# A change to a kernel

A Trainium2 kernel in raw Bass. Each change is traced through the code before it is run; then its result is given, and at the end why.

## The inputs

From the reference program:

~~~python
D_MODEL = 1024
BATCH = 1
SEQ = 512
DEPTH = 1
HEAD_DIM = 64
MIX_WIDTH = D_MODEL
ATTN_WIDTH = MIX_WIDTH // 2
FOURIER_WIDTH = MIX_WIDTH - ATTN_WIDTH
N_FOURIER_GROUPS = FOURIER_WIDTH // HEAD_DIM
N_Q_HEADS = ATTN_WIDTH // HEAD_DIM
Q_PER_KV = 4
N_KV_HEADS = N_Q_HEADS // Q_PER_KV
KV_WIDTH = N_KV_HEADS * HEAD_DIM
IN_PROJ_WIDTH = FOURIER_WIDTH + ATTN_WIDTH + 2 * KV_WIDTH
WINDOW = 128
BLOCK = 128
N_BUCKETS = 32
MAX_DISTANCE = 128
N_EXPERTS = 16
CAPACITY_FACTOR = 2
D_EXPERT = 1024
N_ADA = 6
EPS = 1e-6
DEPTH_2 = 2
BLOCK_Q = 128
NORM_EPS = 1e-6
MLA_HEADS = 8
MLA_Q_RANK = 256
MLA_KV_RANK = 128
MLA_NOPE = 64
MLA_ROPE = 32
MLA_V = 64
ROPE_BASE = 10000.0
DIFF_HEADS = 4
DIFF_QK = 64
DIFF_V = 2 * DIFF_QK
DIL_CONFIGS = ((128, 1), (512, 4), (2048, 16))
DIL_GROUPS = len(DIL_CONFIGS)
DIL_HEADS_PER_GROUP = 4
SB_HEADS = 4
D_FF = 2816
CONV_WIDTH = 3
EVEN_IN = sum(EVEN_SPLITS)
EVEN_OUT = MLA_HEADS * MLA_V + DIFF_HEADS * DIFF_V
SB_QKV = SB_HEADS * HEAD_DIM
def setup_inputs(seed=0):
    out = dict(first_inputs(seed))
    for name, value in second_inputs(seed + 1).items():
        if name != "x":
            out[name + "_2"] = value
    return out
def setup_inputs(seed=0):
    import zlib
    import numpy as np
    out = dict(_drawn_inputs(seed))
    spreads = {}
    factors = {'norm_mix_g': 8.0,
     'norm_ffn_g': 5.161,
     'b_fourier': 2.827,
     'q_norm_g': 8.0,
     'k_norm_g': 8.0,
     'sink': 8.0,
     'ev_cq_g_2': 6.716,
     'ev_ckv_g_2': 3.635,
     'ev_lam_k2_2': 34.176,
     'ffn_conv_b_2': 16.749,
     'ev_lam_q1_2': 8.0,
     'ev_lam_k1_2': 8.0,
     'ev_lam_q2_2': 5.296,
     'ev_subln_g_2': 8.0,
     'ev_post_g_2': 6.221,
     'od_pre_g_2': 5.303,
     'od_post_g_2': 6.708,
     'ffn_pre_g_2': 3.275,
     'ffn_post_g_2': 4.685}
    for name, (base, spread) in spreads.items():
        noise = np.random.default_rng([zlib.crc32(name.encode()), seed]).standard_normal(out[name].shape)
        drawn = base * np.exp(spread * noise) if base else spread * noise
        out[name] = __import__('jax').numpy.asarray(drawn.astype(out[name].dtype))
    for name, factor in factors.items():
        out[name] = (out[name] * factor).astype(out[name].dtype)
    return out
~~~

## The kernel

This version passes the check below. Parts that the changes do not touch are left out, as marked.

~~~python
import math
from contextlib import ExitStack
import numpy as np
import concourse.bass as bass
from concourse import mybir
F32 = mybir.dt.float32
F32R = mybir.dt.float32r
ALU = mybir.AluOpType
ACT = mybir.ActivationFunctionType
AX_X = mybir.AxisListType.X
P = 128
S = 512
TT = S // P
# ... lines 14 to 36 left out
SLAB = 2048
ADA_C = 6 * D // SLAB
# ... lines 39 to 49 left out
    at = {}
# ... lines 51 to 107 left out
    at, w = {}, 0
    for name, v in table.items():
        at[name] = (w, v.shape[1])
# ... lines 111 to 118 left out
def build(nc, t, out, CONST_AT):
    VEC = vec_columns()
    with ExitStack() as ctx:
# ... lines 122 to 124 left out
        def sem(name):
            if name not in sems:
                sems[name] = ctx.enter_context(nc.semaphore(name))
            return sems[name]
        def alias(name, shape, before=0, dtype=F32R):
# ... lines 130 to 140 left out
        moe_high = alias("moe_high", [P, 2, SLAB], dtype=F32)
        w_high = ctx.enter_context(nc.sbuf_tensor("w_high", [P, 2, SLAB], F32R))
        ring_low = alias("ring_low", [P, RING, SLAB])
        ring = sb("ring", [P, RING, SLAB])
# ... lines 145 to 148 left out
        CONST_W = CONST_AT["rel"][0] + 2 * SLAB
        assert SB_CONST == CONST_AT["rel"][0] + SLAB and SB_CONST + 10 * P + 2 * P <= CONST_W
# ... lines 151 to 159 left out
        norm_area = alias("norm_area", [P, 2 * SLAB], dtype=F32)
# ... lines 161 to 170 left out
        TOK_AT = 2 * SLAB - (SQ + 3) * S
# ... lines 172 to 181 left out
        w_third = alias("w_third", [P, SLAB], 4 * SLAB)
        w_keys = alias("w_keys", [P, 2, SLAB], 2 * SLAB)
# ... lines 184 to 186 left out
        w_tail = alias("w_tail", [P, SLAB], LOW_OD + 5 * S * 2)
        work = sb("work", [P, WORK])
# ... lines 189 to 199 left out
        assert CONST_AT["dil2"][0] + S == MASKS + SLAB
# ... lines 201 to 220 left out
        at = (len(VEC_GROUPS) - 1) * P + 16 + 3 * DT
# ... lines 222 to 283 left out
        assert MOE_TAIL + 4 * SLAB <= WORK
# ... lines 285 to 304 left out
        out_even = Area(5 * SLAB).take(DT, S)
# ... lines 306 to 326 left out
        out_odd = Area(4 * SLAB).take(DT, S)
# ... lines 328 to 353 left out
        def slab_view(g):
            n = slot_of(g)
            if n < RING:
                return ring[:, n, :]
            if n in HIGH_SLOTS:
                return moe_high[:, n - HIGH_SLOTS[0], :]
            if n in TAIL_SLOTS:
                at = MOE_TAIL + SLAB * (n - TAIL_SLOTS[0])
                return work[:, at:at + SLAB]
            if n in CONST_SLOTS:
                at = MASKS + SLAB * (n - CONST_SLOTS[0])
                return const[:, at:at + SLAB]
            if n in NORM_SLOTS:
                at = SLAB * (n - NORM_SLOTS[0])
                return norm_area[:, at:at + SLAB]
            at = 4 * (n - H_SLOTS[0])
            return hT[:, at:at + 4, :].rearrange("p a b -> p (a b)")
        def two_places(n):
# ... lines 372 to 375 left out
            if n in TAIL_SLOTS:
                at = MOE_TAIL + SLAB * (n - TAIL_SLOTS[0])
                return work[:, at:at + 2 * SLAB]
            if n in CONST_SLOTS:
                return const[:, MASKS:MASKS + 2 * SLAB]
# ... lines 381 to 394 left out
        def viewed(words, shape):
            g = len(slabs)
            shape_of[g] = (words, shape)
            return shape(slab_view(g)[:, 0:words])
# ... lines 399 to 408 left out
        def loaded(eng, g):
            eng.wait_ge(slot_loaded(slot_of(g)), loaded_at[g])
        split_slabs = []
        high_place, high_before, high_holder = [], [], {}
        def split(gvs, third=None, first=None):
            for i, (g, _) in enumerate(gvs):
                n = len(split_slabs)
                if first and i < 2:
                    place = i
                elif i == third:
                    place = 2
                else:
                    place = 1 - [x for x in high_place if x < 2][-1]
                if first and i < 2:
                    high_before.append(first[i])
                else:
                    high_before.append(slabs[high_holder[place]][1:] if place in high_holder else None)
                high_holder[place] = g
                high_place.append(place)
                split_slabs.append(g)
            return len(split_slabs) - len(gvs)
        def split_into(gvs, places):
            for (g, _), place in zip(gvs, places):
                high_before.append(None)
                high_holder[place] = g
                high_place.append(place)
                split_slabs.append(g)
            return len(split_slabs) - len(gvs)
        def high_of(n, words):
            if high_place[n] == 3:
                return ring_low[:, LOW_SLOT, 0:words]
            if high_place[n] == 6:
                return w_tail[:, 0:words]
            if high_place[n] == 7:
                return h_high[:, 2:6, :].rearrange("p k n -> p (k n)")[:, 0:words]
            if high_place[n] > 3:
                return w_keys[:, high_place[n] - 4, 0:words]
            return w_third[:, 0:words] if high_place[n] == 2 else w_high[:, high_place[n], 0:words]
        def halves(g):
            n = split_slabs.index(g)
            words, shape = shape_of[g]
            return shape(high_of(n, words)), shape(ring_low[:, slot_of(g), 0:words])
        def ready_pe(pe, g):
            if g in split_slabs:
                pe.wait_ge(sem("split_low"), split_slabs.index(g) + 1)
            else:
                loaded(pe, g)
        def split_act(act, n):
            g = split_slabs[n]
            loaded(act, g)
            if high_before[n] is not None:
                act.wait_ge(*high_before[n])
# ... lines 461 to 493 stand in the diff
                o.then_inc(sem("split_low"), 1)
        def out1_half_act(act, part):
            g = split_slabs[OUT1_SPLIT]
            at = slice(SLAB // 2 * part, SLAB // 2 * (part + 1))
            if not part:
                loaded(act, g)
                act.wait_ge(*high_before[OUT1_SPLIT])
            o = act.activation(high_of(OUT1_SPLIT, SLAB)[:, at], slab_view(g)[:, at], ACT.Copy)
            if part:
                o.then_inc(sem("split_high"), 1)
        def out1_high_act(act, k):
            if k < DT // 2:
                act.wait_ge(sem("four_copied"), k + 1)
            else:
                act.wait_ge(*WIN_A.out(TT * (k - DT // 2 + 1) - 1))
            act.activation(y_high1[:, k, :], ymix[:, k, :], ACT.Copy).then_inc(sem("out_high"), 1)
        def out1_low_dve(dve, k):
            dve.wait_ge(sem("out_high"), k + 1)
            dve.tensor_tensor(h_high[:, k, :], ymix[:, k, :], y_high1[:, k, :].bitcast(F32), ALU.subtract).then_inc(sem("out_low"), 1)
        def out2_high_act(act, k):
            act.activation(y_high2[:, k, :], ymix[:, k, :], ACT.Copy).then_inc(sem("out_high"), 1)
        def out2_low_dve(dve, k):
            dve.wait_ge(sem("out_high"), DT + k + 1)
            dve.tensor_tensor(h_high[:, k, :], ymix[:, k, :], y_high2[:, k, :].bitcast(F32), ALU.subtract).then_inc(sem("out_low"), 1)
        def out3_high_act(act, k):
            act.activation(y_high2[:, k, :], y_odd[k], ACT.Copy).then_inc(sem("out_high"), 1)
        def out3_low_dve(dve, k):
            dve.wait_ge(sem("out_high"), 2 * DT + k + 1)
            dve.tensor_tensor(y_odd_low[k], y_odd[k], y_high2[:, k, :].bitcast(F32), ALU.subtract).then_inc(sem("out_low"), 1)
        w_ada = t["w_ada"][0]
        ada_w = []
        def plan_ada(c):
            for k in range(DT):
                v = slab_view(len(slabs))
                ada_w.append((plan([(v, w_ada[P * k:P * k + P, SLAB * c:SLAB * c + SLAB])], sem("ada_used"), len(ada_w) + 1), v))
        plan_ada(0)
        w_in = t["w_in"][0]
        in_u = [plan_cols(w_in, 256 * j, 256, sem("in1_done"), TT * (j + 1)) for j in range(2)]
        in_q = []
        for j in range(2):
            viewed(SLAB, lambda x: x.rearrange("p (k r n) -> p k r n", k=DT, r=2))
            v = slab_view(len(slabs)).rearrange("p (k r b c) -> p k r b c", k=DT, r=2, b=2)
            pieces = [(v[:, :, r, b, :], w_in[:, S + 256 * b + 128 * j + HD * r:S + 256 * b + 128 * j + HD * r + HD]
                       .rearrange("(k p) n -> p k n", p=P)) for r in range(2) for b in range(2)]
            in_q.append((plan(pieces, sem("in1_done"), 2 * TT + 2 * (j + 1)),
                         v.rearrange("p k r b c -> p k r (b c)")))
        in_kv = plan_cols(w_in, 1024, 256, sem("in1_done"), 2 * TT + 4 + 2)
        v = slab_view(len(slabs))[:, 0:8 * DFT_W].rearrange("p (k o c n) -> p k o c n", k=2, o=2, c=2)
        dft_w = (plan([(v, t["dft"].rearrange("(k p) o c n -> p k o c n", p=P))], sem("dft_done"), 2 * TT), v)
        for c in range(1, ADA_C):
            plan_ada(c)
        w_out = t["w_out"][0]
        out1_w = []
        for j in range(4):
            v = viewed(SLAB, lambda x: x.rearrange("p (k n) -> p k n", k=DT))
            cs = slice(256 * j, 256 * j + 256)
# ... lines 550 to 574 left out
        for m in range(MOE_N):
            v = slab_view(len(slabs)).rearrange("p (k n) -> p k n", k=2)
# ... lines 577 to 583 left out
        ev_cq = plan_cols(ew, 0, 256, sem("evin_done"), 2)
        ev_kv = plan_cols(ew, 256, 160, sem("evin_done"), 4)
        ev_dq = [plan_cols(ew, 416 + 256 * j, 256, sem("evin_done"), 4 + 2 * (j + 1)) for j in range(2)]
        wq = t["ev_w_uq_2"][0].rearrange("(k p) (h c) -> k p h c", p=P, h=MLA_H)
        v = slab_view(len(slabs))[:, 0:2 * 768].rearrange("p (k n) -> p k n", k=2)
# ... lines 589 to 593 left out
        ev_dk = [plan_cols(ew, 928 + 256 * j, 256, sem("evin_done"), 8 + 2 * (j + 1)) for j in range(2)]
        wkv = t["ev_w_ukv_2"][0].rearrange("p (h c) -> p h c", h=MLA_H)
        v = slab_view(len(slabs))[:, 0:2 * MLA_H * NOPE].rearrange("p (r n) -> p r n", r=2)
        ev_ukv = (plan([(v[:, r, :].rearrange("p (h c) -> p h c", h=MLA_H), wkv[:, :, NOPE * r:NOPE * r + NOPE]) for r in range(2)],
                       sem("mlak_done"), 2 * TT), v)
        ev_dv = [plan_cols(ew, 1440 + 256 * j, 256, sem("evin_done"), 12 + TT * (j + 1)) for j in range(2)]
        ev_out = [plan_cols(t["ev_w_out_2"][0], 256 * j, 256, sem("out2_done"), 2 * (j + 1)) for j in range(4)]
        def plan_ffn(i):
            up, down = [], []
            wu, wd = t["ffn_w_up_2"][i], t["ffn_w_down_2"][i]
            for j in range(FT):
                v = viewed(SLAB, lambda x: x.rearrange("p (k b c) -> p k b c", k=DT, b=2))
# ... lines 606 to 617 left out
        od_out = [plan_cols(t["od_w_out_2"][0], 512 * j, 512, sem("out3_done"), 4 * (j + 1)) for j in range(2)]
        ffn_w.append(plan_ffn(1))
        IN_SPLIT = split(in_u + in_q + [in_kv], first=[(sem("ada_used"), EARLY - 1 + i) for i in range(2)])
        OUT1_SPLIT = split(out1_w)
        EV_SPLIT = split([ev_cq, ev_kv] + ev_dq + ev_dk + ev_dv, third=2, first=[(sem("moe_used"), n) for n in high_free])
        OUT2_SPLIT = split_into(ev_out, (3, 4, 5, 2))
# ... lines 624 to 627 left out
        OUT3_SPLIT = split_into(od_out, (6, 7))
# ... lines 629 to 688 left out
        class Attention:
            def __init__(self, units, scale, s, pt, out_banks, ahead, before, copy_own, pe_bias=False, first_banks=(), scaled_bias=False, turns_first=False):
# ... lines 691 to 695 left out
                self.first = before.end if before else 0
                self.end = self.first + len(units)
# ... lines 698 to 718 left out
            def multiplied(self, u):
                return sem("att_pv"), self.first + u + 1
            def out(self, u):
# ... lines 722 to 724 left out
                return sem("att_out"), self.first - self.late0 + u + 1 - late
# ... lines 726 to 728 left out
        WIN_A = Attention(win_units, HD ** -0.5, s1, [[pt1[:, i, r, :] for r in range(2)] for i in range(2)], [7], 2, None, False, scaled_bias=True)
        EVEN_A = Attention(even_units, None, s2, [[pt2[:, i, r, :] for r in range(2)] for i in range(2)], [6, 7], 2, WIN_A, False, pe_bias=True,
                           first_banks=([4, 5], [6, 7]))
        s3 = HeadRows([[v[:, r, :] for r in range(2)] for v in (s3_work[:, 0], s3_work[:, 1], s3_masks)])
        DIL_A = Attention(dil_units, HD ** -0.5, s3, pt3, [6, 7], 2, EVEN_A, False, scaled_bias=True, turns_first=True)
        def sub_sum(pe, v):
            pe.wait_ge(*EVEN_A.out(MLA_UNITS + v))
            pe.matmul(bank[EVEN_A.out_banks[v % 2]][:, HALF + v:HALF + v + 1], squared_sub[:, v % 2, :], ones[:, 0:1], start=True,
                      stop=True).then_inc(sem("sub_summed"), 1)
        def attention_pe(pe, att, after_scores=None, before_last=None, steps=None):
            units, s = att.units, att.s
            n, u0 = len(units), att.first
            def scores(u, c0, c1):
                for c in range(c0, c1):
# ... lines 743 to 745 left out
                    if at - att.seg0 >= len(SCORE_BANKS) + len(att.first_banks):
                        if att.pe_bias:
                            pe.wait_ge(sem("att_exp"), 2 * (u0 + u - 1))
# ... lines 749 to 758 left out
            def turn(u, c0, c1):
                at = att.turned(u - 1)[1] if u else att.chunk0
                for c in range(c0, c1):
                    r, j0, m = units[u].chunks[c]
                    if units[u].kind == "late":
                        pe.wait_ge(sem("att_exp"), 2 * (u0 + u) + r + 1)
# ... lines 765 to 816 left out
        def attention_act(act, att, before_unit=None):
            units, s = att.units, att.s
            n, u0 = len(units), att.first
            def exponents(u):
# ... lines 821 to 824 left out
                for r in range(2):
# ... lines 826 to 832 left out
                    act.activation(row, src, ACT.Exp, scale=scale, bias=st_neg[:, u % 4, r:r + 1], accum_out=den)\
                       .then_inc(sem("att_exp"), 1)
            def turned(u):
                at = att.turned(u - 1)[1] if u else att.chunk0
                for c, (r, j0, m) in enumerate(units[u].chunks):
                    act.wait_ge(sem("att_turned"), at + c + 1)
                    if c == 0 and u >= 2:
                        act.wait_ge(*att.multiplied(u - 2))
                    act.activation(att.pt[u % 2][r][:, P * j0:P * (j0 + m)],
                                   bank[TURN_BANKS[(at + c - att.chunk0) % 2]][:, 0:P * m], ACT.Copy).then_inc(sem("att_pt"), 1)
            def out(u):
                o = bank[att.out_banks[u % len(att.out_banks)]]
                act.wait_ge(*att.multiplied(u))
                if units[u].kind == "late":
                    act.activation(spread_rec[:, u % 2, :], o[:, P:2 * P], ACT.Copy).then_inc(sem("att_spread"), 1)
                elif units[u].kind == "minus":
                    act.activation(units[u].out, o[:, 0:P], ACT.Copy)
# ... lines 850 to 852 left out
                else:
                    act.activation(units[u].out, o[:, 0:P], ACT.Copy).then_inc(sem("att_out"), 1)
# ... lines 855 to 865 left out
        def attention_dve(dve, mark, att, before_unit=None, steps=None):
            units, s = att.units, att.s
            n, u0 = len(units), att.first
            def seen(value):
                dve.wait_ge(sem("dve_link"), value)
            for step in steps or range(n + att.mult_after):
# ... lines 872 to 904 left out
                if 0 <= v < n:
                    dve.wait_ge(sem("att_exp"), 2 * (u0 + v + 1))
                    rec = st_rec[:, v % 4, :]
                    if units[v].kind == "late":
                        if v >= 4:
                            dve.wait_ge(*att.multiplied(v - 4))
                        dve.reciprocal(rec, st_den[:, v % 4, :]).then_inc(sem("att_probs"), 2)
                    elif units[v].kind == "minus":
# ... lines 913 to 939 left out
        WIDE_STEPS = {"wide_act": {n: ["part", "root"] + ["kept"] * (n in LATE) for n in WIDE},
                      "wide_pe": {n: ["first", "second", "sums"] + ["spread"] * (n not in ("ffn", "fpost1")) for n in WIDE}}
        moe_square = TwoParts(*(Area(TOK_AT + TT * D + 2 * S * i).take(2, S) for i in range(2)), Area(HOT_AT + DT // 2 * S).take(2, S), square[:, 1:3, :])
        post_square = Area(DT * S).take(DT, S)
        even_square = Area(7 * SLAB).take(DT, S)
# ... lines 945 to 995 left out
        def wide_part(act, name):
            act.wait_ge(*wide_step(name, "second"))
            act.activation(WIDE_PART, bank[SUM_BANK][:, :], ACT.Copy).then_inc(wide_step(name, "part")[0], 1)
# ... lines 999 to 1004 left out
        def wide_keep(act, name):
            act.wait_ge(*wide_step(name, "spread"))
            act.activation(root[:, :], bank[SPREAD_BANK][:, :], ACT.Copy).then_inc(wide_step(name, "kept")[0], 1)
        def wide_sum(pe, name, ks):
# ... lines 1009 to 1013 left out
            mm.then_inc(wide_step(name, "first" if ks[0] == 0 else "second")[0], 1)
# ... lines 1015 to 1017 left out
        def token_sums(pe, name, last):
            pe.wait_ge(*wide_step(name, "part"))
# ... lines 1020 to 1060 left out
        def gain_x_act(act, name, ready, gain, third, behind=0, between=()):
            if not between:
                root_table(act)
            for k in range(DT + behind):
                if k < len(between):
                    split_act(act, between[k])
                if k < DT:
                    act.wait_ge(*ready(k))
                    act.activation(h_high[:, k, :], xT[:, k, :], ACT.Copy, scale=gain(k)).then_inc(sem("x_gained"), 1)
# ... lines 1070 to 1084 left out
        def start_late_pe(pe, step, name, tiles, early, sums):
            def norm_part(at):
                for what in sums.get(at, ()):
                    if what == "first":
# ... lines 1089 to 1095 left out
            for k in range(DT):
                pe.wait_ge(*gained(name, k + 1))
                for i, (g, st, mv, m, w) in enumerate(tiles):
                    if k == 0:
                        pe.wait_ge(sem("split_high"), highs(split_slabs.index(g)))
# ... lines 1101 to 1124 left out
        def out_norm_act(act, step, name, o, after=None):
# ... lines 1126 to 1157 left out
        def start_pe(pe, banks, tiles, kts, after=None, begun=0):
# ... lines 1159 to 1181 left out
        def split_tokens(gv, low, i, c0, n):
            hi, lo = halves(gv[0])
            t = slice(P * i, P * i + P)
            p = [x for k in range(DT) for x in three(hi[:, k, c0:c0 + n], lo[:, k, c0:c0 + n], h_high[:, k, t], low[:, k, t])]
            return (gv[0], [x[1] for x in p], [x[0] for x in p], P, n)
        def copy_out(eng, name, i, nb, o, m, w, scale=1.0):
            eng.wait_ge(sem(f"{name}_done"), i + 1)
            src = bank[i % nb][0:m, 0:w]
            eng.activation(o, src, ACT.Copy, scale=scale).then_inc(sem(f"{name}_copied"), 1)
# ... lines 1191 to 1195 left out
        evin_tiles = ([split_columns(ev_cq, low_ev, 0), split_columns(ev_cq, low_ev, P), split_columns(ev_kv, low_ev, 0), split_columns(ev_kv, low_ev, 64, 96)]
# ... lines 1197 to 1268 left out
        def sb_high_act(act, h):
            act.wait_ge(sem("sb_keep"), h + 1)
            act.activation(sb_high[:, :], sb_lk, ACT.Copy).then_inc(sem("sb_high"), 1)
# ... lines 1272 to 1274 left out
        def sb_out_act(act, h):
            act.wait_ge(sem("sb_pv"), h + 1)
            act.activation(half(sb_out, h)[:, h // 2, :], bank[4][0:HD, :], ACT.Copy).then_inc(sem("sb_out"), 1)
# ... lines 1278 to 1308 left out
        def ff_high_act(act, i, k):
# ... lines 1310 to 1312 left out
            act.activation(ff_half(k)[0], ff[:, k, :], ACT.Copy).then_inc(sem("ff_high"), 1)
# ... lines 1314 to 1316 left out
        def down_halves(i, half, slab):
            for j in range(FT // 2):
# ... lines 1319 to 1322 left out
                if n <= (OD_SPLIT if i == 0 else len(split_slabs) - 1):
# ... lines 1324 to 1329 left out
        def _(sp):
# ... lines 1331 to 1348 left out
                    sp.dma_start(vec_row[r:r + n, g, :], vec_source(name)[off:off + n, :]).then_inc(sem("late_vec_loaded"), 16)
                    r += n
            for g in range(DT + 2, MOE_0):
                load(g)
            for g in range(MOE_0, MOE_0 + MOE_N, 2):
                if g - MOE_0 < len(moe_slots) and slot_of(g) == HIGH_SLOTS[0]:
                    sp.wait_ge(sem("out1_done"), DT)
                if g - MOE_0 < len(moe_slots) and slot_of(g) == TAIL_SLOTS[2]:
                    sp.wait_ge(*WIN_A.out(len(win_units) - 1))
                if before_in_slot[g] is None and slot_of(g) == H_SLOTS[0]:
                    sp.wait_ge(sem("out1_done"), DT)
                if before_in_slot[g] is None and slot_of(g) == CONST_SLOTS[0]:
                    sp.wait_ge(sem("chan_done"), 1)
                if before_in_slot[g] is None and slot_of(g) == NORM_SLOTS[0]:
                    sp.wait_ge(*wide_step("ffn", "sums"))
                load(g)
            for g in range(MOE_0 + MOE_N, len(slabs)):
                if g == MOE_0 + MOE_N + 2:
                    sp.wait_ge(sem("moe_used"), slot_holds[CONST_SLOTS[1]] - MOE_0 + 1)
                    sp.dma_start(const[:, SB_CONST:SB_CONST + 3 * S], t["const"][:, SB_CONST:SB_CONST + 3 * S])\
                      .then_inc(sem("tables_loaded"), 16)
                if g == ffn_w[0][0][0][0]:
                    sp.wait_ge(sem("evin_done"), len(evin_tiles))
                    sp.dma_start(const[:, MASKS:MASKS + SLAB], t["const"][:, MASKS:MASKS + SLAB]).then_inc(sem("tables_loaded"), 16)
                load(g)
            for i in range(TT):
                for j in range(2):
                    sp.wait_ge(sem("y_ready"), 2 * i + j + 1)
                    sp.dma_start(out[0][P * i:P * i + P, S * j:S * j + S], x_tok[:, i, S * j:S * j + S]).then_inc(sem("y_stored"), 16)
            sp.wait_ge(sem("y_stored"), 16 * 2 * TT)
        @block.gpsimd
        def _(pool):
            pool.wait_ge(sem("ada_used"), DT)
            pool.memset(chan_w, 0.0).then_inc(sem("pool_cleared"), 1)
            pool.wait_ge(sem("pool_cleared"), 1)
            pool.memset(relb[N_BUCKETS:N_BUCKETS + 1], 1.0).then_inc(sem("pool_cleared"), 1)
            pool.dma_start(wf[0:HD].rearrange("c (g d) -> c g d", g=8), t["w_fourier"][0].rearrange("g c d -> c g d"))\
                .then_inc(sem("front_loaded"), 16)
            pool.dma_start(relb[0:N_BUCKETS], t["rel_bias"]).then_inc(sem("front_loaded"), 16)
            for o, name in ((qg_col, "q_norm_g"), (kg_col, "k_norm_g")):
                for b in range(2):
                    pool.dma_start(o[HD * b:HD * b + HD], t[name].rearrange("a n -> n a")).then_inc(sem("gain_loaded"), 16)
            pool.dma_start(subln_g, t["ev_subln_g_2"].rearrange("a n -> n a")).then_inc(sem("gain_loaded"), 16)
            pool.dma_start(sink_b, t["sink"].to_broadcast([P, N_HEADS])).then_inc(sem("gain_loaded"), 16)
            for i, name in enumerate(("ev_lam_q1_2", "ev_lam_k1_2", "ev_lam_q2_2", "ev_lam_k2_2")):
                pool.dma_start(lam_b[:, i, :], t[name].to_broadcast([P, HD])).then_inc(sem("gain_loaded"), 16)
            pool.wait_ge(sem("bias_stored"), 16)
            pool.wait_ge(sem("in1_done"), len(in1_tiles))
            pool.dma_start(bias1, bass.AP(bias_dram.tensor, P - 1, [[BIAS_W, P], [P * SKEW, N_HEADS], [1, 3 * P]]))\
                .then_inc(sem("bias_loaded"), 16)
            pool.wait_ge(sem("four_copied"), TT)
# ... lines 1400 to 1409 stand in the diff
            def turn_vec(g):
                n = sum(x[1] for x in VEC_GROUPS[g])
                o = bank[6][:, P * (g - 1):P * (g - 1) + n] if g else bank[1][:, 0:n]
                pe.transpose(o, vec_row[0:n, g, :], ident[0:n, 0:n]).then_inc(sem("vec_turned"), 1)
            pe.wait_ge(sem("vec_loaded"), 16 * len(VEC_GROUPS[0]))
            turn_vec(0)
            pe.wait_ge(sem("x_loaded"), 16)
            for k in range(DT):
                if k >= 4:
                    pe.wait_ge(sem("x_copied"), k - 3)
                for i in range(TT):
                    mm = pe.transpose(bank[2 + k % 4][:, P * i:P * i + P], x_tok[:, i, P * k:P * k + P], ident)
                mm.then_inc(sem("x_turned"), 1)
            wide_sum(pe, "mix", range(4))
            wide_sum(pe, "mix", range(4, DT))
            token_sums(pe, "mix", False)
            pe.wait_ge(sem("silu_c"), 1)
            pe.wait_ge(sem("cleared"), 1)
            def ada_slab(m):
                loaded(pe, ada_w[m][0])
                c, k = divmod(m, DT)
                row = silu_0[:, k, (1, 1, 0)[c]:(2, 3, 2)[c]]
                for j in range(TT):
                    mm = pe.matmul(bank[ADA_BANK[c > 0]][32 * j:32 * j + row.shape[1], :], row,
                                   ada_w[m][1][:, S * j:S * j + S], start=(m in (0, DT)), stop=(m in (DT - 1, 3 * DT - 1)))
                mm.then_inc(sem("ada_used"), 1)
            def ada_turn(part):
                pe.wait_ge(sem("ada_row"), 2 * (part + 1))
                for q in range(TT):
                    mm = pe.transpose(bank[ADA_BANK[part]][:, P * q:P * q + 98], mod_row[0:98, part, P * q:P * q + P],
                                      ident[0:98, 0:98])
                mm.then_inc(sem("ada_turned"), 1)
            for m in range(DT):
                ada_slab(m)
                if m == 0:
                    wide_spread(pe, "mix")
            ada_turn(0)
            def in1_after(i):
                if i == 6:
                    pe.wait_ge(sem("late_vec_loaded"), 16 * sum(len(g) for g in VEC_GROUPS[1:]))
                    for g in range(1, len(VEC_GROUPS)):
                        turn_vec(g)
                if i == 4:
                    pe.wait_ge(sem("tables_loaded"), 32)
                    pe.wait_ge(sem("front_loaded"), 32)
                    pe.wait_ge(sem("pool_cleared"), 2)
                    pe.matmul(bank[5][0:N_HEADS, :], relb[0:N_BUCKETS + 1, :], cst("bucket")[0:N_BUCKETS + 1, :], start=True,
                              stop=True).then_inc(sem("bias_sum"), 1)
                if QK_AT < i <= QK_AT + len(NORM_QK):
                    rms_sum(pe, "qk", NORM_QK, i - QK_AT - 1)
            begun = in1_tiles[0:4]
            for k in range(DT):
                pe.wait_ge(sem("h1_ready"), k + 1)
                if k == 0:
                    pe.wait_ge(sem("split_high"), IN_SPLIT + 1)
# ... lines 1465 to 1484 left out
            loaded(pe, g)
# ... lines 1486 to 1528 left out
            for m in range(DT):
                w_hi, w_lo = (x[:, :, P * (m % 2):P * (m % 2) + P] for x in halves(out1_w[m // 2][0]))
                pe.wait_ge(sem("split_high"), OUT1_SPLIT + m // 2 + 1)
# ... lines 1532 to 1611 left out
            def gate_up_pe(i, e, w):
                g, v = moe_w[24 * i + 8 * e + w]
                if w % 2 == 0:
                    loaded(pe, g)
# ... lines 1616 to 1631 left out
            def down_pe(i, e, w):
                g, v = moe_w[24 * i + 16 + 4 * e + w]
                if w % 2 == 0:
                    loaded(pe, g)
# ... lines 1636 to 1686 left out
            start_late_pe(pe, "evin", "evpre", evin_tiles[0:4], 0,
                          {DT + 1: ["first"], DT + 3: ["second"], DT + 4: ["sums"], DT + 6: ["spread"]})
            def rope_pe(j):
                g, v = ev_uq
                if j == 0:
                    loaded(pe, g)
# ... lines 1693 to 1712 left out
            def key_pe(n):
                g, v = ev_ukv
                if n == 0:
                    loaded(pe, g)
# ... lines 1717 to 1722 left out
            def evin_after(i):
# ... lines 1724 to 1744 left out
                if i in (17, 18):
                    pe.wait_ge(sem("mlak_copied"), MLA_H + 2 * (i - 16))
                    pe.wait_ge(sem("even_dve"), 4)
                    attention_pe(pe, EVEN_A, steps=[i - 17])
            project_pe(pe, "evin", [0, 1, 2, 3], evin_tiles, after=evin_after, skip=4)
            pe.wait_ge(sem("evin_copied"), len(evin_tiles) - 2)
            attention_pe(pe, EVEN_A, steps=[2])
            pe.wait_ge(sem("evin_copied"), len(evin_tiles))
            attention_pe(pe, EVEN_A, steps=range(3, len(even_units) + 1 + EVEN_A.ahead))
            pe.wait_ge(*EVEN_A.out(EVEN_A.last("late")))
            out2_tiles = [split_features(g, h_high, lambda v, k, c=c: v[:, k, P * c:P * c + P], y=y_high2) for g, _ in ev_out for c in range(2)]
# ... lines 1756 to 1777 left out
            def ffn_pe(i):
                up, down = ffn_w[i]
                up_tiles = [split_features(g, low_ff, lambda v, k, b=b: v[:, k, b, :]) for g, _ in up for b in range(2)]
                start_late_pe(pe, "up", f"fpre{i}", up_tiles[0:4], 2,
                              {3: ["first"], DT - 1: ["second"], DT: ["sums"], DT + 6: ["spread"]})
# ... lines 1783 to 1792 left out
                for j, (g, _) in enumerate(down):
                    ready_pe(pe, g)
                    hi, lo = halves(g)
                    for k2 in range(2):
# ... lines 1797 to 1799 left out
                        for m in DOWN_ORDER:
# ... lines 1801 to 1803 left out
                            c = slice(P * m, P * m + P)
# ... lines 1805 to 1818 left out
            start_late_pe(pe, "odin", "odpre", odin_tiles[0:4], 2,
                          {3: ["first"], DT - 1: ["second"], DT: ["sums"], DT + 6: ["spread"]})
# ... lines 1821 to 1831 left out
            for g, _ in od_out:
                hi, lo = halves(g)
                for c in range(4):
                    at = slice(P * c, P * c + P)
# ... lines 1836 to 1876 left out
        def _(act):
# ... lines 1878 to 1881 left out
            def copy_vec(g):
# ... lines 1883 to 1885 left out
                act.activation(vec[:, P * g:P * g + n], src, ACT.Copy).then_inc(sem("vec_copied"), 1)
# ... lines 1887 to 1895 left out
            def ada_rows(part):
                if part:
                    act.wait_ge(sem("pool_cleared"), 3)
                act.wait_ge(sem("ada_used"), 3 * DT if part else DT)
                for j in range(2):
                    rows = slice(32 * j, 32 * j + 1 + part)
                    r = act.activation(mod_row[rows, part, :], bank[ADA_BANK[part]][rows, :], ACT.Copy)
# ... lines 1903 to 1909 left out
            for i, (o, m, w) in enumerate(in1_out):
# ... lines 1911 to 1913 left out
                if i == 4:
                    act.wait_ge(sem("bias_sum"), 1)
                    act.activation(bias_row[0:N_HEADS, :], bank[5][0:N_HEADS, :], ACT.Copy, scale=HD ** 0.5).then_inc(sem("bias_row"), 1)
# ... lines 1917 to 1933 left out
            for c in range(2):
                w = bank[4 + c][0:HD, :].rearrange("p (f b d) -> p f b d", b=2, d=HD)
                for b in range(2):
                    act.activation(chan_w[HD * b:HD * b + HD, c, :, HD * b:HD * b + HD], w[:, :, b, :], ACT.Copy)\
                       .then_inc(sem("chan_copied"), 1)
            for i in range(2 * TT):
                f, odd = divmod(i, 2)
                act.wait_ge(sem("dft_done"), i + 1)
                act.activation(seq_dft[:, :, f, odd:HALF + 2:2], bank[i % 4][:, 0:2 * DFT_W].rearrange("p (c n) -> p c n", c=2),
                               ACT.Copy).then_inc(sem("dft_copied"), 1)
            act.wait_ge(sem("v_turned"), 1)
            act.activation(v1[:, :, :].rearrange("p i n -> p (i n)"), bank[4][:, :], ACT.Copy).then_inc(sem("v_turned"), 1)
# ... lines 1946 to 1961 left out
            def copy_h(k):
                act.wait_ge(sem("htok_turned"), k + 1)
                act.activation(h_tok[:, :, P * k:P * k + P], bank[4 + k % 2][:, :].rearrange("p (i d) -> p i d", i=TT), ACT.Copy)\
# ... lines 1965 to 1972 left out
            act.activation(shift_row, bank[7][:, 0:N_EXP], ACT.Copy).then_inc(route_step("shift_copied")[0], 1)
# ... lines 1974 to 1987 left out
            act.activation(small[:, 80:80 + 2 * DT], bank[0][:, 0:2 * DT], ACT.Copy).then_inc(route_step("pairs_copied")[0], 1)
# ... lines 1989 to 1992 left out
            act.activation(aff_T[0:N_EXP, :], bank[4][0:N_EXP, :], ACT.Copy).then_inc(route_step("affT_copied")[0], 1)
            def rows_act(i, j):
                act.wait_ge(sem("gathered"), 2 * i + j + 1)
                act.wait_ge(sem("slots_copied"), i + 1)
                act.activation(x_rows[:, S * j:S * j + S], bank[GATHER_BANK[j]][:, :], ACT.Copy, scale=inv_slot[:, i % 2:i % 2 + 1])\
# ... lines 1998 to 2003 left out
            def pick_act(i):
                act.wait_ge(sem("pick_turned"), i + 1)
                act.activation(pick[:, :], bank[6][:, :], ACT.Copy).then_inc(sem("pick_copied"), 1)
# ... lines 2007 to 2009 left out
            def turned_act(i, e):
                act.wait_ge(sem("act_turned"), i * 2 + (e + 1))
                act.activation(act_T[:, e, :, :].rearrange("p a b -> p (a b)"), bank[5][:, :], ACT.Copy)\
                   .then_inc(sem("actT_copied"), 1)
            def y_act(i, e):
                act.wait_ge(sem("moe_used"), i * (2 * E_SLABS) + 16 + 4 * (e + 1))
                for c in range(2):
                    act.activation(y_high[HD * e:HD * e + HD, S * c:S * c + S], bank[6 + e][HD * c:HD * c + HD, :], ACT.Copy)\
                       .then_inc(sem("y_high"), 1)
            for j in range(2):
                rows_act(0, j)
            for j in range(2):
                gathered_act(0, j)
            for i in range(PAIRS):
                more = i + 1 < PAIRS
                silu_expert_act(i, 0)
                turned_act(i, 0)
                pick_act(i)
                if more:
                    rows_act(i + 1, 0)
                silu_expert_act(i, 1)
                if more:
                    rows_act(i + 1, 1)
                turned_act(i, 1)
                if more:
                    gathered_act(i + 1, 0)
                    gathered_act(i + 1, 1)
                y_act(i, 0)
                if not more:
                    root_table(act)
                y_act(i, 1)
            gain_x_act(act, "evpre", lambda k: (sem("scattered"), (PAIRS - 1) * DT + k + 1), lambda k: col("ev_pre_g_2", k),
                       EV_SPLIT + 2, behind=DT, between=(EV_SPLIT, EV_SPLIT + 1))
            for n in range(3):
                act.wait_ge(sem("evin_copied"), n + 1)
                rms_square(act, "c", NORM_C, n // 2, n % 2)
            split_act(act, EV_SPLIT + 3)
            for n in range(2):
                rms_root(act, "c", NORM_C, n)
            split_act(act, EV_SPLIT + 4)
            split_act(act, EV_SPLIT + 5)
            for n in range(2):
                act.wait_ge(sem("mlaq_done"), n + 1)
                act.activation(rope_in[:, n, :], bank[4 + n][:, :], ACT.Copy).then_inc(sem("mlaq_copied"), 1)
            split_act(act, EV_SPLIT + 6)
            for n in range(TT):
                if n == 2:
                    split_act(act, EV_SPLIT + 7)
                act.wait_ge(sem("mlaq_done"), 2 + n + 1)
                for r in range(2):
                    act.activation(q_mla[0:NOPE, 2 * n + r, :], half(bank[4 + n], r)[:, :], ACT.Copy).then_inc(sem("mlaq_copied"), 1)
            for n in range(TT):
                act.wait_ge(sem("mlak_done"), n + 1)
                for r in range(2):
                    act.activation(k_mla[0:NOPE, 2 * n + r, :], half(bank[4 + n], r)[:, :], ACT.Copy).then_inc(sem("mlak_copied"), 1)
            act.wait_ge(sem("even_dve"), 4)
            act.wait_ge(sem("tables_loaded"), 48)
            act.activation(diag_mask, causal[:, S - P:S], ACT.Copy)
            act.activation(ident_r, ident, ACT.Copy)
            for n in range(TT):
# ... lines 2070 to 2081 stand in the diff
            attention_act(act, EVEN_A, out2_parts_act)
            act.wait_ge(*EVEN_A.out(EVEN_A.last("minus")))
            root_table(act)
            act.wait_ge(sem("sub_dve"), 1)
            act.activation(var_sub, var_sub, ACT.Sqrt).then_inc(sem("sub_root"), 1)
            for k in range(4, DT):
                act.wait_ge(sem("sub_dve"), 2 + k - 3)
                out2_high_act(act, k)
            out_norm_act(act, "out2", "evpost", out_even, lambda k: split_act(act, UP_SPLIT[0] + (k - 1) // 2) if k in (1, 3) else None)
            def last_x(i):
                act.wait_ge(sem("x_last_turned"), i + 1)
                for j in range(2):
                    act.activation(x_tok[:, i, S * j:S * j + S], bank[X_TOKEN_BANK[i % 2][j]][:, :], ACT.Copy)\
                       .then_inc(sem("x_last_copied"), 1)
            def ffn_act(i):
                gain_x_act(act, f"fpre{i}", lambda k: added(("evpost", "odpost")[i], k + 1),
                           lambda k: col("ffn_pre_g_2", DT * i + k), UP_SPLIT[i] + 2)
                cb, cw = VEC["ffn_conv_b_2"] + 44 * i, VEC["ffn_conv_w_2"] + 132 * i
                for j in range(FT):
                    if j:
                        split_act(act, UP_SPLIT[i] + j + 2)
                    for b in range(2):
                        f = FT * b + j
                        n = 2 * j + b
                        act.wait_ge(sem("up_scaled"), 2 * FT * i + n + 1)
                        if j >= 2:
                            act.wait_ge(sem("up_act"), FT * i + j - 1)
                        act.activation(conv[:, j % 2, b, :], u_ff[:, j % 2, b, :], ACT.Identity,
                                       scale=vec[:, cw + 88 + f:cw + 89 + f], bias=vec[:, cb + f:cb + f + 1])\
                           .then_inc(sem("up_tap"), 1)
                    if j == FT - 2:
                        for k in range(2):
                            ff_high_act(act, i, k)
                    act.wait_ge(sem("up_conv"), 2 * FT * i + 2 * j + 1)
                    act.activation(conv[:, j % 2, 0, :], conv[:, j % 2, 0, :], ACT.Silu).then_inc(sem("up_silu"), 1)
                down_halves(i, lambda k: ff_high_act(act, i, k), lambda n: split_act(act, n))
                root_table(act)
                for n, m in enumerate(DOWN_ORDER):
                    if n < DT - 1:
                        act.wait_ge(sem("down_done"), (DT - 1) * i + n + 1)
                    else:
                        act.wait_ge(sem("down_used"), FT * i + FT)
                    wide_square(act, f"fpost{i}", n, bank[m][:, :])
                wide_part(act, f"fpost{i}")
                if i == 1:
                    last_x(0)
                wide_root(act, f"fpost{i}")
                if i == 0:
                    split_act(act, OD_SPLIT + 1)
            ffn_act(0)
            gain_x_act(act, "odpre", lambda k: added("fpost0", k + 1), lambda k: col("od_pre_g_2", k), OD_SPLIT + 2)
            act.activation(sb_ones[:, 0, :], cst("later_keys"), ACT.Copy)
            act.activation(sb_ones[:, 1, :], ones, ACT.Copy)
# ... lines 2135 to 2161 left out
        def _(dve):
# ... lines 2163 to 2179 left out
            def ada_rows_dve(part):
                if part:
# ... lines 2182 to 2184 left out
                dve.wait_ge(sem("ada_used"), 3 * DT if part else DT)
                for j in range(2, TT):
                    rows = slice(32 * j, 32 * j + 1 + part)
                    r = dve.tensor_copy(mod_row[rows, part, :], bank[ADA_BANK[part]][rows, :])
                r.then_inc(sem("ada_row"), 1)
            def ada_columns(part):
                dve.wait_ge(sem("ada_turned"), part + 1)
                turned = bank[ADA_BANK[part]][:, :].rearrange("p (q j r) -> p j q r", q=TT, j=TT)
                for c in ((0,), (1, 2))[part]:
                    link(dve.tensor_tensor(mod_v[:, c], turned[:, :, :, c - part], b_v[:, c], ALU.add))
# ... lines 2195 to 2243 left out
            def low_h(k):
                dve.wait_ge(sem("htok_copied"), k + 1)
                at = slice(P * k, P * k + P)
# ... lines 2247 to 2307 left out
            def y_dve(i, e):
                for c in range(2):
                    dve.wait_ge(sem("y_high"), 4 * i + 2 * e + c + 1)
                    y = slice(HD * e, HD * e + HD), slice(S * c, S * c + S)
# ... lines 2312 to 2348 left out
            R = slice(NOPE, NOPE + ROPE)
            cos, sin = cst("rope_cos"), cst("rope_sin")
            for i, (o, m, w) in enumerate(evin_out):
# ... lines 2352 to 2358 left out
                n = [split_slabs[EV_SPLIT + x] for x in range(8)].index(evin_tiles[i][0])
                if (i + 1 == len(evin_tiles) or evin_tiles[i + 1][0] != evin_tiles[i][0]) and 0 < n < 6:
# ... lines 2361 to 2381 left out
                if i in (11, 12):
                    j = i - 11
                    for b in range(TT):
                        at = slice(ROPE * b, ROPE * b + ROPE)
# ... lines 2386 to 2388 left out
                if i in (17, 18):
                    attention_dve(dve, mark, EVEN_A, steps=[i - 17])
# ... lines 2391 to 2397 left out
            def out2_parts_dve(u):
                diff_bias(u)
                if u in (6, 8, 10, 12):
                    out_split_dve(dve, OUT2_SPLIT, (u - 6) // 4, (u - 6) // 2 % 2)
                if u in (19, 21, 23, 25):
                    out_split_dve(dve, OUT2_SPLIT, 2 + (u - 19) // 4, (u - 19) // 2 % 2)
                if u in (20, 22, 24, 26):
                    dve.wait_ge(*EVEN_A.out(4 * ((u - 20) // 2) + 3))
                    out2_low_dve(dve, (u - 20) // 2)
            attention_dve(dve, mark, EVEN_A, out2_parts_dve, range(2, len(even_units) + 3))
            link(dve.scalar_tensor_tensor(add_sub, den_sub, EPS, den_sub, ALU.mult, ALU.mult))
            dve.wait_ge(sem("sub_summed"), 16)
            for b in range(2):
                o = dve.scalar_tensor_tensor(var_sub[:, b:16:2], bank[EVEN_A.out_banks[b]][:, HALF + b:HALF + 16:2], 1.0 / DIFF_V,
# ... lines 2412 to 2494 left out
            def out3_parts_dve(u):
                if 2 <= u <= 5:
                    out_split_dve(dve, OUT3_SPLIT, (u - 2) // 2, (u - 2) % 2)
# ... lines 2498 to 2536 left out
~~~

## The check

Each version is built for the chip and then run in the instruction-level simulator with its race detector on. The run must end, and the outputs must be finite and agree with the reference within bounds. A version can fail by a data race, a semaphore race, a deadlock, NaN or inf, wrong values, a read of memory that it has not written, or a refusal by the build. The simulator fills memory that was never written with NaN and refuses most reads of bytes that still belong to an earlier tile.

## Change 1, to the kernel above

~~~diff
--- before.py
+++ after.py
@@ -461,33 +461,26 @@
             words = shape_of[g][0]
             act.activation(high_of(n, words), slab_view(g)[:, 0:words], ACT.Copy).then_inc(sem("split_high"), 1)
         def highs(n):
-            return n + 1 - (len(od_out) if n > OUT3_SPLIT else 0)
+            return n + 1 - (len(ev_out) if n > OUT2_SPLIT else 0) - (len(od_out) if n > OUT3_SPLIT else 0)
         def split_dve(dve, n):
             g = split_slabs[n]
             dve.wait_ge(sem("split_high"), highs(n))
             words = shape_of[g][0]
             dve.tensor_tensor(ring_low[:, slot_of(g), 0:words], slab_view(g)[:, 0:words], high_of(n, words).bitcast(F32),
                               ALU.subtract).then_inc(sem("split_low"), 1)
-        def out_split_act(act, base, i, part):
+        def out_split_pool(pool, base, i, part):
             g = split_slabs[base + i]
             at = slice(SLAB // 2 * part, SLAB // 2 * (part + 1))
-            loaded(act, g)
-            act.activation(high_of(base + i, SLAB)[:, at], slab_view(g)[:, at], ACT.Copy)\
-               .then_inc(sem("split_high") if part else sem("out_half"), 1)
-        def out3_split_pool(pool, i, part):
-            g = split_slabs[OUT3_SPLIT + i]
-            at = slice(SLAB // 2 * part, SLAB // 2 * (part + 1))
             loaded(pool, g)
-            pool.tensor_copy(high_of(OUT3_SPLIT + i, SLAB)[:, at], slab_view(g)[:, at]).then_inc(sem("out3_high"), 1)
+            pool.tensor_copy(high_of(base + i, SLAB)[:, at], slab_view(g)[:, at])\
+                .then_inc(sem("out3_high") if base == OUT3_SPLIT else sem("out2_high"), 1)
         def out_split_dve(dve, base, i, part):
             g = split_slabs[base + i]
             at = slice(SLAB // 2 * part, SLAB // 2 * (part + 1))
             if base == OUT3_SPLIT:
                 dve.wait_ge(sem("out3_high"), 2 * i + part + 1)
-            elif part:
-                dve.wait_ge(sem("split_high"), base + i + 1)
             else:
-                dve.wait_ge(sem("out_half"), i + 1)
+                dve.wait_ge(sem("out2_high"), 2 * i + part + 1)
             o = dve.tensor_tensor(ring_low[:, slot_of(g), at], slab_view(g)[:, at], high_of(base + i, SLAB)[:, at].bitcast(F32),
                                   ALU.subtract)
             if part:
@@ -1400,10 +1393,20 @@
             pool.wait_ge(sem("pool_cleared"), 2)
             pool.memset(mod_row[:, 1:ADA_C, :], 0.0).then_inc(sem("pool_cleared"), 1)
             pool.dma_start(w_rt, t["w_router"][0].rearrange("(k p) e -> p k e", p=P)).then_inc(sem("router_loaded"), 16)
+            pool.wait_ge(sem("evin_done"), len(evin_tiles))
+            for i in range(len(ev_out)):
+                if i == 1:
+                    pool.wait_ge(sem("att_exp"), 2 * (EVEN_A.first + 2 * TT))
+                if i == 2:
+                    pool.wait_ge(sem("att_exp"), 2 * (EVEN_A.first + 4 * TT))
+                if i == 3:
+                    pool.wait_ge(*EVEN_A.multiplied(4 * TT - 1))
+                for part in range(2):
+                    out_split_pool(pool, OUT2_SPLIT, i, part)
             pool.wait_ge(sem("odin_done"), len(odin_tiles))
             for i in range(len(od_out)):
                 for part in range(2):
-                    out3_split_pool(pool, i, part)
+                    out_split_pool(pool, OUT3_SPLIT, i, part)
         @block.tensor
         def _(pe):
             pe.wait_ge(sem("const_loaded"), 16)
@@ -2070,12 +2073,6 @@
                 act.wait_ge(sem("mlak_done"), TT + n + 1)
                 act.activation(v_mla[:, n, :], bank[4 + n][:, :], ACT.Copy).then_inc(sem("mlak_copied"), 1)
             def out2_parts_act(u):
-                if u == 4:
-                    act.wait_ge(sem("evin_done"), len(evin_tiles))
-                if u in (4, 5, 9, 10):
-                    out_split_act(act, OUT2_SPLIT, *{4: (0, 0), 5: (0, 1), 9: (1, 0), 10: (1, 1)}[u])
-                if u in (18, 20, 22, 24):
-                    out_split_act(act, OUT2_SPLIT, 2 + (u - 18) // 4, (u - 18) // 2 % 2)
                 if u in (19, 21, 23, 25):
                     act.wait_ge(*EVEN_A.out(4 * ((u - 19) // 2) + 3))
                     out2_high_act(act, (u - 19) // 2)
~~~

### Trace

1. The diff, hunk by hunk.
 - `highs(n)` now also subtracts `len(ev_out)` = 4 for `n > OUT2_SPLIT`.
 - `out_split_act` and `out3_split_pool` merge into `out_split_pool`, which increments `out2_high` or `out3_high`.
 - `out_split_dve` waits on `out2_high` at `2*i+part+1` instead of `out_half`/`split_high`.
 - The Pool block gains eight copies of [128, 1024] into places 3, 4, 5, 2, with gates on `evin_done`, `att_exp` and `EVEN_A.multiplied(15)`.
 - `out2_parts_act` loses its eight copies and its `evin_done` wait.

2. Does the `split_high` count still match? The split order starts with IN (2+2+1 = 5), OUT1 (4), EV (2+2+2+2 = 8), so `OUT2_SPLIT` = 17. After EV, ACT has made 17 increments; OUT2 used to add 4 and now adds none. The next ACT split is `UP_SPLIT[0] + (k - 1) // 2` in `out_norm_act`. If UP follows OUT2 directly, that is n = 21: `highs(21)` = 22 - 4 = 18, and ACT's increment is the 18th. Later slabs past OUT3 subtract 4 and 2, which agrees with six silent slabs.

3. What about `highs` inside OUT2? It gives 18 for n = 17 and 15 to 17 for n = 18 to 20, which mean nothing. The printed callers are `split_dve` and `start_late_pe` for evin, up and odin, none on ev_out. The printed `ready_pe` uses `split_low`, which `out_split_dve` still raises on part 1. The out2 lines 1756-1777 and `start_pe` are left out; a raw `split_high` wait there cannot be judged.

4. `out2_high`: Pool increments 1..8 in the order (0,0),(0,1),...,(3,1).
 - DVE u = 6, 8, 10, 12 gives (0,0),(0,1),(1,0),(1,1), waiting for 1, 2, 3, 4. DVE u = 19, 21, 23, 25 gives (2,0),(2,1),(3,0),(3,1), waiting for 5 to 8.
 - There is one incrementer, and each Q7 takes Pool instructions in FIFO order, so a count cannot be met by a later copy before an earlier one. `out3_high` keeps counting 1..4 on its own semaphore.

5. Operand legality: `pool.tensor_copy` reads an SBUF slab and writes an F32R SBUF view. The old `out3_split_pool` had the same form, with places 6 and 7 in SBUF. The new places are `ring_low`, `w_keys` and `w_third`, all SBUF aliases; no PSUM is touched, which is the Trainium skill's limit for GpSimd in "PSUM — Partial Sum Buffer". The low half is the source minus the high, so rounding details of the high cancel out.

6. Place 3, i = 0: `ring_low[:, LOW_SLOT]`. Who last used these bytes? The second half of `low_ev`, which the evin matmuls read; the slabs of the EV group lie in other slots, also the unsplit ev_ukv, whose release is `mlak_done`, not `evin_done`.
 - Pool waits `evin_done >= len(evin_tiles)` = 4+4+4+8 = 20. PE waits `mlak_copied` at `MLA_H + 2*(i-16)`, so 10 and 12, at tiles 17 and 18. The value 12 is 8 key copies plus all 4 V copies, so every ev_ukv matmul is issued and copied before the last tile.
 - Matmuls complete in program order, as the Trainium skill's TensorE page says, so `evin_done` = 20 follows all of them. ACT's split reads of dv slabs precede `split_high`, DVE's subtract and the PE reads. Closed.
 - ACT used to be at u = 4, later than this, but the only explicit wait there was the same `evin_done`. Lines defining `LOW_SLOT` are left out.

7. Place 4, i = 1: `w_keys[0]` is work bytes from 2*SLAB to 3*SLAB. The declarations of `q_mla` and `k_mla` are left out; each has 8 heads of 512 words = 2 SLAB, so one fits `w_keys` exactly and half 0 is heads 0-3.
 - Which units read heads 0-3? `out2_high_act(k)` waits `EVEN_A.out(4*k+3)` for `ymix[:, k]`, which is two heads of 64. So unit = 4*pair + block, and heads 0-3 are units 0-7.
 - The gate is `att_exp >= 2*(first + 8)`. ACT increments twice per unit from `attention_act`, cumulatively over WIN_A, so this is the end of unit 7's exponents. Those need unit 7's scores, and PE completes in order, so all score matmuls of units 0-7 are done. Unit 8's scores, possibly in flight, use heads 4-7.

8. Place 5, i = 2: heads 4-7, units 8-15. The gate `2*(first + 16)` is the end of unit 15's exponents. Same argument; the differential units have their own operands, whose places are in omitted lines.

9. Place 2, i = 3: `w_third` at 4*SLAB, size SLAB, which equals `v_mla` (4 x 512). V is read by the PV product, not the scores, so exponents would not be enough. The gate here is `multiplied(15)`, that is `att_pv` at first + 16, after the last MLA product. The different gate fits the different reader.

10. Could the new waits close a cycle?
 - DVE u = 10 waits for Pool (1,0), which needs unit 7's exponents. DVE has passed steps 7 to 9, and ACT no longer waits for anything extra before unit 7.
 - DVE u = 19 needs unit 15's exponents; ACT's first hook wait is at u = 19, on `out(3)`.
 - DVE u = 23 needs `multiplied(15)`. `range(2, len + 3)` puts DVE's last work on a unit three steps behind, so step 18 covers unit 15. PE needs the transposes and ACT's copies for 15, which require no DVE step as late as 23.
 - Pool does nothing else between its router DMA and these gates, and the od copies wait for `odin_done` much later.

11. Does removing ACT's `evin_done` wait expose later ACT writes? `out2_high_act` at u = 19 writes `y_high2` after `EVEN_A.out(3)`. PE issues steps from 3 on only after all evin tiles, and unit 3's product follows them in order. So ACT remains behind evin's reads.

12. Slab reuse: Pool reads `slab_view(g)` after `loaded(pool, g)`. DVE waits for that part's Pool increment before writing `ring_low[:, slot_of(g), at]`, and only the same half `at`, so even an in-place alias is ordered. The slab's release `out2_done` comes after PE, after `split_low`, after DVE. The next load is behind all of it. UP splits that reuse place 2 take `high_before` from `slabs`, still `out2_done`.

13. Weighing. No printed line gives a fault. The riskiest access is Pool's early write of `w_keys[0]` while attention is running; it is closed by `pool.wait_ge(sem("att_exp"), 2 * (EVEN_A.first + 2 * TT))`. What remains is the unseen work layout, where ACT's old program order might have protected another buffer (a race), and an unseen raw `split_high` wait (a hang). The three gates match keys, keys and values so exactly that a pass is forecast.

Verdict before the run: it passes the check (chance of passing: 86 in 100).

### Result

The version passed the check. It also gave the right result on a Trainium2 chip.

## Why change 1 passed

A near version failed with a data race:

~~~text
RaceCondition: Single-core race (core 0)
WRITE(w_third) without proper synchronization with prior op READ(work) which is PE instruction #3026, but this WRITE is only synchronized with PE instructions through #3013.
Prior Instruction I-4573 :  PE Matmult out=[dt.float32@bank7_set:[[512, 64], [1, 128]]] in=[dt.float32@moe_high_set+1024:[[4096, 128], [1, 128]], dt.float32@work_set+8576:[[19616, 128], [1, 64]]] start_tensor_calc=True stop_tensor_calc=False tile_size=(128, 64) tile_position=(0, 0) 
[cut]
~~~

From that version to this one:

~~~diff
--- before.py
+++ after.py
@@ -1400,4 +1400,6 @@
                 if i == 2:
                     pool.wait_ge(sem("att_exp"), 2 * (EVEN_A.first + 4 * TT))
+                if i == 3:
+                    pool.wait_ge(*EVEN_A.multiplied(4 * TT - 1))
                 for part in range(2):
                     out_split_pool(pool, OUT2_SPLIT, i, part)
~~~

The easiest place to break is Pool's fourth copy, `i` = 3, which writes `w_third` while attention still runs. `w_third` starts at `4 * SLAB` = 8192 words of `work`. The near version's message names a WRITE of `w_third` against a PE Matmult reading `work_set+8576`, 64 wide: 384 words into `w_third`.

That fits likely head 6 (384 / 64) of `v_mla` block 0. If each four units share one pair of heads, as step 7 infers, head 6 belongs to units 12 to 15, and output bank 7, the odd bank of `[6, 7]`, likely makes it unit 13 or 15.

Without the added line, the last attention gate before that copy was `att_exp` at `2 * (EVEN_A.first + 4 * TT)`. It shows unit 15's exponents done, hence its scores, but not the product that reads V later. The message says the same: the write is ordered only through PE #3013, the read is #3026. `pool.wait_ge(*EVEN_A.multiplied(4 * TT - 1))` waits for `att_pv` at first + 16, unit 15's product, and PE completes matmuls in program order (skill page). If the key places hold only what score matmuls read, as steps 7 and 8 infer, the exponent gates are enough for them, and the pass agrees. The rule comes from the code and the message.

The trace in hindsight. The forecast was right. Step 9 decided it: V is read by the product, so exponents are not enough, which is what the near run shows. Recounted: 20 evin tiles, `OUT2_SPLIT` = 17, `highs(21)` = 18, `mlak_copied` 12. Steps 7 and 9 inferred the layout of `q_mla`, `k_mla` and `v_mla` from left-out lines; the message supports only the one for V. Step 10's three-step lag of DVE and step 12's account of the UP splits also rest on unprinted lines. The pass settles, for the simulator, the doubts of steps 3 and 13 about an unseen `split_high` wait and another buffer in `work`; the chip gave the right result in its own run.

To carry over. When copies into reused memory move to another engine during attention, match each gate to the last reader of those bytes: an exponent count releases what the scores read, but values need the count of the product that reads them or one that follows it.
